# Residual network with two attention layers, convolution, pooling, MLPs and gated FFN

A Trainium2 kernel in raw Bass, and a series of changes to it. Each change is traced through the code, then its result is given.

Weight blocks stream into a ring of `RING` = 4 slots, and each is split into a high part `wh` and a low part `wl`, so that the PE forms a weight product from three matmuls. Tile T accumulates in bank `T % 4` of `PS`; the PE raises `blocks_done` when a block is finished, and `open_tile` makes it wait on `bank_free` before it reuses a bank. The vector and scalar engines read the banks, apply norms, gates, softmax and residual adds, and split the results into `XH` and `XL` for the next phase. On the vector engine, `step` and `sig` attach an increment to an instruction and wait for it before the next one issues, with `chain[0]` counting the increments of `dve`. Dedicated semaphores such as `v_meta_free`, `hvar`, `hsd`, `hexp_done` and `p_out_done` carry the hand-overs between engines in the last attention layer.

## The inputs

The reference program's inputs, by name, type and shape:

~~~text
x: float32 [1, 512, 1024]
positions: int32 [1, 512]
sandwich_gains: float32 [2, 4, 1024]
even_w_in: float32 [1, 1024, 2208]
even_sc_kernel: float32 [1, 3, 512]
even_q_norm: float32 [1, 384]
even_w_uq: float32 [1, 384, 768]
even_kv_norm: float32 [1, 256]
even_w_ukv: float32 [1, 256, 1024]
even_w_out: float32 [1, 1024, 1024]
odd_w_pw1: float32 [1, 1024, 2048]
odd_b_pw1: float32 [1, 2048]
odd_w_dw: float32 [1, 31, 1024]
odd_b_dw: float32 [1, 1024]
odd_ln_g: float32 [1, 1024]
odd_ln_b: float32 [1, 1024]
odd_w_pw2: float32 [1, 1024, 1024]
odd_b_pw2: float32 [1, 1024]
mlp_w1: float32 [2, 1024, 4096]
mlp_w2: float32 [2, 4096, 1024]
meta_tokens_2: float32 [16, 1024]
norm1_w_2: float32 [1, 1024]
w_in_2: float32 [1, 1024, 2056]
b_fgate_2: float32 [1, 8]
q_norm_w_2: float32 [1, 64]
k_norm_w_2: float32 [1, 64]
w_pool_2: float32 [1, 4, 128, 128]
pool_scale_2: float32 [1, 512]
w_out_2: float32 [1, 1024, 1024]
norm2_w_2: float32 [1, 1024]
w_gate_2: float32 [1, 1024, 2816]
w_up_2: float32 [1, 1024, 2816]
w_down_2: float32 [1, 2816, 1024]
~~~

## The kernel

This version passes the check below. Parts that the changes do not touch are left out, as marked.

~~~python
from contextlib import ExitStack
import numpy as np
import concourse.bass as bass
from concourse import mybir
F32 = mybir.dt.float32
F32R = mybir.dt.float32r
I32 = mybir.dt.int32
ALU = mybir.AluOpType
ACT = mybir.ActivationFunctionType
AX = mybir.AxisListType
P = 128
D = 1024
S = 512
KT = D // P
EPS = 1e-6
NEG = -1e30
RING = 4
SLOTS = 8
SCW = 512
QR, KVR, ROPE, HEADS, NOPE, DV = 384, 256, 32, 8, 64, 64
QK = NOPE + ROPE
HALF = ROPE // 2
ROPE_DMAS = 2 * 2 * HEADS
Q_CLEAR = 80
TAPS = 31
PAD = TAPS // 2
PE_TAPS = 12
FF = 4096
CHUNK = 16
NCHUNK = FF // P // CHUNK
META = 16
HD = 64
WINDOWS = (2, 4, 8, 16)
L2 = META + S
DECAY_DMAS = HEADS * 2 * 3
FF2 = 2816
HT2 = FF2 // P
_COLS = [("gains", 64), ("norm1_2", 8), ("norm2_2", 8), ("b_pw1", 16), ("w_dw", 8 * TAPS), ("b_dw", 8),
         ("ln_g", 8), ("ln_b", 8), ("b_pw2", 8), ("sc", 12), ("q_norm", 3), ("kv_norm", 2),
         ("pool_scale", 4), ("q_norm_2", 1), ("k_norm_2", 1), ("b_fgate", 1), ("inv_freq", 1)]
COL, NCOL = {}, 0
for _name, _n in _COLS:
    COL[_name] = NCOL
    NCOL += _n
_PHASES = [("w_in", 19, 19), ("up_q", 3, 6), ("up_kn", 1, 4), ("up_v", 1, 4), ("w_out", 8, 8)]
for _c in range(NCHUNK):
    _PHASES += [(f"mlp0_up{_c}", CHUNK, CHUNK), (f"mlp0_down{_c}", 8 * CHUNK // SLOTS, 8)]
_PHASES += [("pw1", 16 + 2 * KT, 16 + KT), ("pw2", 8, 8)]
for _c in range(NCHUNK):
    _PHASES += [(f"mlp1_up{_c}", CHUNK, CHUNK), (f"mlp1_down{_c}", 8 * CHUNK // SLOTS, 8)]
_PHASES += [("w_in_2", 17, 17), ("pool", 1, 4), ("w_out_2", 8, 8), ("ffn_up", 2 * HT2, 2 * HT2), ("ffn_down", 24, 8)]
BLOCK0, TILE0 = {}, {}
NBLK = NTILE = 0
for _name, _b, _t in _PHASES:
    BLOCK0[_name], TILE0[_name] = NBLK, NTILE
    NBLK += _b
    NTILE += _t
_JOBS = [("meta", 1, D), ("x0", KT, D), ("q_lat", 3, QR), ("kv_lat", 2, KVR), ("m1", KT, D), ("x1", KT, D),
         ("m2", KT, D), ("x2", KT, D), ("ln", KT, D), ("m3", KT, D), ("x3", KT, D), ("m4", KT, D),
         ("x4", KT, D), ("x5", KT, D)]
JOB = {name: i for i, (name, _, _) in enumerate(_JOBS)}
SSQ_ADDS = [sum(t for _, t, _ in _JOBS[:i + 1]) for i in range(len(_JOBS))]
JOB_D = [d for _, _, d in _JOBS]
OPERANDS = ["x0", "x1", "x2", "ln", "x3", "x4", "x5"]
OPN = {name: i for i, name in enumerate(OPERANDS)}
ENTRIES = ["x0", "x1", "x2", "x3", "x4", "x5"]
# ... lines 67 to 71 left out
SQUARES = {name: KT * i for i, name in enumerate(OPERANDS)}
# ... lines 73 to 80 left out
def build(nc, x_t, meta_t, positions, vectors, weights, out_t):
    ctx = ExitStack()
    with ctx:
        def sb(name, shape, dt=F32):
            return ctx.enter_context(nc.sbuf_tensor(name, shape, dt))
        def sem(name):
            return ctx.enter_context(nc.semaphore(name))
        KB = 1024
# ... lines 89 to 92 left out
        X = sb("X", [P, KT, S])
        m_area = sb("m_area", [P, 16 * KB // 4])
        XH = sb("XH", [P, KT, S], F32R)
        XL = sb("XL", [P, KT, S], F32R)
        tmp = sb("tmp", [P, 2, S])
        sqb = sb("sqb", [P, 2, S])
        ssq = sb("ssq", [P, S])
# ... lines 100 to 116 left out
        def at(name, base, off, shape, dt=F32):
            return nc.alloc_sbuf_tensor_at(name, shape, dt, offset=base + off)
        A = nc.lookup_mloc(arena).addr
        MA = nc.lookup_mloc(m_area).addr
        QH = at("QH", A, 0, [P, HEADS, S], F32R)
        QL = at("QL", A, 16 * KB, [P, HEADS, S], F32R)
        KH = at("KH", A, 32 * KB, [P, HEADS, S], F32R)
        KL = at("KL", A, 48 * KB, [P, HEADS, S], F32R)
        VH = at("VH", A, 64 * KB, [P, 4, S], F32R)
        VL = at("VL", A, 72 * KB, [P, 4, S], F32R)
        PH = at("PH", A, 80 * KB, [P, 4, S], F32R)
# ... lines 128 to 130 left out
        LH = at("LH", A, 64 * KB, [P, 5, S], F32R)
        LL = at("LL", A, 74 * KB, [P, 5, S], F32R)
# ... lines 133 to 137 left out
        PL = at("PL", MA, 8 * KB, [P, 4, S], F32R)
        M = at("M", MA, 0, [P, KT, S])
# ... lines 140 to 143 left out
        HH = at("HH", A, 0, [P, HT2, S], F32R)
        HL = at("HL", A, 44 * KB, [P, HT2, S], F32R)
        UW = S + 2 * PAD
        U = at("U", A, 0, [P, 2, UW])
        UH = at("UH", A, 6 * KB, [P, 2, UW], F32R)
        UL = at("UL", A, 12 * KB, [P, 2, UW], F32R)
# ... lines 150 to 155 left out
        K2L = at("K2L", A, 25 * KB, [P, 4, L2], F32R)
        V2H = at("V2H", A, 34 * KB, [P, 5, S], F32R)
        V2L = at("V2L", A, 44 * KB, [P, 5, S], F32R)
        P2H = at("P2H", A, 54 * KB, [P, 5, S], F32R)
        P2L = at("P2L", A, 64 * KB, [P, 5, S], F32R)
        CQ = at("CQ", A, 74 * KB, [P, 2, S], F32R)
        CK = at("CK", A, 78 * KB, [P, 2, L2], F32R)
# ... lines 163 to 171 left out
        PS = ctx.enter_context(nc.psum_tensor("PS", [P, 8, S], F32))
        STAT, RB, HB, META_BANK = 4, 5, 6, 7
        def gain(layer, which, k):
            return vec[:, COL["gains"] + (layer * 4 + which) * KT + k:][:, 0:1]
        def col(name, i=0):
            return vec[:, COL[name] + i:COL[name] + i + 1]
        ENTRY_GAIN = {"x0": lambda k: gain(0, 0, k), "x1": lambda k: gain(0, 2, k), "x2": lambda k: gain(1, 0, k),
                      "x3": lambda k: gain(1, 2, k), "x4": lambda k: col("norm1_2", k), "x5": lambda k: col("norm2_2", k)}
        M_GAIN = {"x1": lambda k: gain(0, 1, k), "x2": lambda k: gain(0, 3, k), "x3": lambda k: gain(1, 1, k),
                  "x4": lambda k: gain(1, 3, k)}
# ... lines 182 to 200 left out
        r2_done = sem("r2_done")
        dve = sem("dve")
        act = sem("act")
        angles = sem("angles")
        trig_done = sem("trig_done")
        meta_split = sem("meta_split")
        lat_done = sem("lat_done")
        rope_done = sem("rope_done")
        kpe_in, qpe_in = sem("kpe_in"), sem("qpe_in")
        ev_hi = sem("ev_hi")
        ev_lo = sem("ev_lo")
        s_done, neg_max, exp_done, p_done = sem("s_done"), sem("neg_max"), sem("exp_done"), sem("p_done")
        t_done, ph_done, pl_done, pv_done = sem("t_done"), sem("ph_done"), sem("pl_done"), sem("pv_done")
        yh_done, yl_done = sem("yh_done"), sem("yl_done")
        hid = sem("hid")
        gate_z, gate_s = sem("gate_z"), sem("gate_s")
        u_done, uh_done, ul_done = sem("u_done"), sem("uh_done"), sem("ul_done")
        sum1_done, mean_done, centred = sem("sum1_done"), sem("mean_done"), sem("centred")
        ln_z, ln_s = sem("ln_z"), sem("ln_s")
        hsq, hstat, hvar, hsd, hexp_done, hb_done = (sem("hsq"), sem("hstat"), sem("hvar"), sem("hsd"),
                                                     sem("hexp_done"), sem("hb_done"))
        v_meta_free = sem("v_meta_free")
        p_out_done = sem("p_out_done")
        fz, fexp, cum_done, decay_in = sem("fz"), sem("fexp"), sem("cum_done"), sem("decay_in")
        pooled_done, pool_h, pool_l = sem("pooled_done"), sem("pool_h"), sem("pool_l")
        out_done = sem("out_done")
        block = ctx.enter_context(nc.Block())
        UNITS = HEADS * 4
        @block.sync
        def _(sp):
            sp.dma_start(vec[:], vectors).then_inc(vec_in, 16)
            sp.dma_start(meta[:], meta_t).then_inc(meta_in, 16)
            sp.dma_start(pos_i[:], positions.broadcast_to((P, S))).then_inc(pos_in, 16)
            for k in range(KT):
                sp.dma_start(X[:, k], x_t[:, k]).then_inc(x_in[k], 16)
                if k in (1, 3, 5):
                    j = k // 2
                    sp.dma_start(raw[:, j], weights[j]).then_inc(raw_in[j], 16)
            sp.dma_start(raw[:, 3], weights[3]).then_inc(raw_in[3], 16)
            with sp.Fori(1, NBLK // RING, 1) as g:
                for j in range(RING):
# ... lines 242 to 251 left out
        def _(pool):
# ... lines 253 to 265 left out
            with pool.Fori(0, NBLK // RING, 1) as g:
                for j in range(RING):
                    pool.wait_ge(w_hi, g * RING + (j + 1))
                    pool.tensor_tensor(wl[:, j], raw[:, j], wh[:, j].bitcast(F32), ALU.subtract).then_inc(w_lo, 1)
            for n in range(NBLK // RING * RING, NBLK):
                pool.wait_ge(w_hi, n + 1)
                pool.tensor_tensor(wl[:, n % RING], raw[:, n % RING], wh[:, n % RING].bitcast(F32),
                                   ALU.subtract).then_inc(w_lo, 1)
        NCONST = 8
        @block.scalar
        def _(sc):
            chain = [0]
            def step(ins):
                chain[0] += 1
                ins.then_inc(act, 1)
                sc.wait_ge(act, chain[0])
            def hi(n):
                if n >= NBLK:
# ... lines 284 to 305 left out
            def root(job):
                sc.wait_ge(var_done, JOB[job] + 1)
                rows = META if job == "meta" else P
                w = 1 if job == "meta" else 4
                sc.activation(sd[0:rows, 0:w], var[0:rows, 0:w], ACT.Sqrt).then_inc(sd_done, 1)
            def keep_r2(entry):
                sc.wait_ge(rb_done, JOB[entry] + 1)
                sc.activation(r2[:], PS[:, RB], ACT.Copy).then_inc(r2_done, 1)
            def operand(entry):
                o = OPN[entry]
                for k in range(KT):
# ... lines 317 to 320 left out
                    else:
                        sc.wait_ge(x_new, KT * (R2N[entry] - 1) + k + 1)
                    sc.activation(XH[:, k], X[:, k], ACT.Copy, scale=ENTRY_GAIN[entry](k)).then_inc(xh, 1)
                    if KT * R2N[entry] + k >= 2:
                        sc.wait_ge(ssq_adds, (SSQ_ADDS[JOB[entry] - 1] + k - 1) if k >= 2 else
                                   SSQ_ADDS[JOB[entry] - 1])
                    sc.activation(sqb[:, k % 2], X[:, k], ACT.Square).then_inc(squares, 1)
            def enter(phase, entry):
                n0 = BLOCK0[phase]
                hi(n0 + 4)
                root(entry)
                hi(n0 + 5)
                keep_r2(entry)
                hi(n0 + 6)
                hi(n0 + 7)
# ... lines 336 to 367 left out
            def ev_copy(dst, src, **kw):
                ev[0] += 1
                sc.activation(dst, src, ACT.Copy, **kw).then_inc(ev_hi, 1)
            def heads_hi(dst, phase, t, done):
                b = (TILE0[phase] + t) % 4
                sc.wait_ge(blocks_done, done)
                ev_copy(dst[0:NOPE, 2 * t], PS[0:NOPE, b])
                ev_copy(dst[NOPE:P, 2 * t + 1], PS[NOPE:P, b])
            nq = BLOCK0["up_q"]
            sc.wait_ge(dve, Q_CLEAR)
            heads_hi(QH, "up_q", 0, nq + 1)
            heads_hi(QH, "up_q", 1, nq + 1)
# ... lines 380 to 395 left out
            def attention(layer, scale):
                U0, H0 = layer * UNITS, layer * HEADS
                for s in range(UNITS + 4):
                    u = s - 2
                    if 0 <= u < UNITS:
                        h, i = divmod(u, 4)
                        if i == 0 and h:
                            sc.wait_ge(pv_done, H0 + h)
                        sc.wait_ge(t_done, U0 + u + 1)
                        q = slice(128 * i, 128 * i + 128)
                        if layer == 0:
                            if u == 0:
                                sc.wait_ge(ev_lo, 12)
                            sc.activation(PH[:, :, q], PS[:, 2 + u % 2].rearrange("p (k q) -> p k q", q=P),
                                          ACT.Copy).then_inc(ph_done, 1)
                        else:
                            sc.activation(P2H[0:META, 4, q], PS[0:META, 5, 0:P], ACT.Copy).then_inc(act, 1)
                            sc.activation(P2H[:, 0:i + 1, q],
                                          PS[:, 4, 0:128 * (i + 1)].rearrange("p (k q) -> p k q", q=P),
                                          ACT.Copy).then_inc(ph_done, 1)
                            chain[0] += 1
                    if s < UNITS:
                        sc.wait_ge(neg_max, U0 + s + 1)
                        c = cols[:, s % 4]
                        if layer == 0:
                            if s >= 4:
                                sc.wait_ge(t_done, U0 + s - 3)
                            sc.activation(prob[:, s % 4], PS[:, s % 2], ACT.Exp, bias=c[:, 1:2], scale=scale,
                                          accum_out=c[:, 2:3]).then_inc(exp_done, 1)
                        else:
                            if s >= 2:
                                sc.wait_ge(t_done, U0 + s - 1)
                            w = 128 * (s % 4 + 1) + META
                            b = 2 * (s % 2)
                            sc.activation(prob2[:, s % 2, 0:w], PS[:, b:b + 2].rearrange("p b n -> p (b n)")[:, 0:w],
                                          ACT.Exp, bias=c[:, 1:2], scale=scale,
                                          accum_out=c[:, 2:3]).then_inc(exp_done, 1)
                    if s >= 6 and (s - 6) % 4 == 0:
                        h = (s - 6) // 4
                        rows = slice(64 * (h % 2), 64 * (h % 2) + 64)
                        sc.wait_ge(pv_done, H0 + h + 1)
                        sc.activation(XH[rows, (4 if layer == 0 else 0) + h // 2], PS[rows, 6 + h % 2],
                                      ACT.Copy).then_inc(yh_done, 1)
# ... lines 439 to 441 left out
            def boundary(entry):
                if entry in M_GAIN:
                    root("m" + entry[1])
                operand(entry)
            def mlp(layer, entry):
                boundary(entry)
                enter(f"mlp{layer}_up0", entry)
                hi_range(BLOCK0[f"mlp{layer}_up0"] + 8, BLOCK0[f"mlp{layer}_up0"] + 64 + 4)
# ... lines 450 to 454 left out
            for i, (kind, j) in enumerate(PW1):
                if kind == "g":
                    sc.wait_ge(gate_z, j + 1)
                    sc.activation(sqb[:, 0], tmp[:, 1], ACT.Sigmoid, bias=col("b_pw1", KT + j)).then_inc(gate_s, 1)
                    sc.wait_ge(u_done, j + 1)
                    if j >= 2:
# ... lines 461 to 472 left out
            for k in range(KT):
                sc.wait_ge(ln_z, k + 1)
                if k >= 2:
                    sc.wait_ge(xl, KT * OPN["ln"] + k - 1)
                sc.activation(sqb[:, k % 2], tmp[:, k % 2], ACT.Silu, bias=col("ln_b", k)).then_inc(ln_s, 1)
                sc.wait_ge(ln_s, k + 1)
                sc.activation(XH[:, k], sqb[:, k % 2], ACT.Copy).then_inc(xh, 1)
            hi_range(BLOCK0["pw2"] + 4, BLOCK0["pw2"] + 8 + 4)
            mlp(1, "x3")
# ... lines 482 to 484 left out
            def head_root(e, keys):
                sc.wait_ge(hvar, e + 1)
                sc.activation(hcol[:, 1, 0:8], hcol[:, 0, 0:8], ACT.Sqrt).then_inc(act if keys else hsd, 1)
                if keys:
                    chain[0] += 1
                    sc.activation(hcol[0:META, 1, 8:10], hcol[0:META, 0, 8:10], ACT.Sqrt).then_inc(hsd, 1)
            for e in range(4):
                head_root(e, False)
# ... lines 493 to 503 left out
            chain[0] += 1
            sc.wait_ge(act, chain[0])
            sc.activation(logf[:, 1], logf[:, 1], ACT.Ln, bias=1.0).then_inc(fexp, 1)
            for e in range(5, 8):
# ... lines 508 to 520 left out
            for i in range(4):
                sc.wait_ge(pooled_done, i + 1)
                sc.wait_ge(blocks_done, n0 + 17)
                sc.activation(XH[:, i], pooled[:, i], ACT.Copy).then_inc(pool_h, 1)
            hi(n0 + 21)
            attention(1, 1.0)
# ... lines 527 to 535 left out
            def silu(pair):
                sc.wait_ge(gate_z, pair + (KT + 1))
                sc.activation(sqb[:, 0], tmp[:, 0], ACT.Silu).then_inc(gate_s, 1)
            silu(0)
            hi(n0 + 7)
# ... lines 541 to 552 left out
        def _(v):
            chain = [0]
            def step(ins):
                chain[0] += 1
                ins.then_inc(dve, 1)
                v.wait_ge(dve, chain[0])
            def sig(ins, s, n):
                ins.then_inc(s, 1)
                v.wait_ge(s, n)
            def tt(out, a, b, op):
                return v.tensor_tensor(out, a, b, op)
            def ts(out, a, s1, op0, s2=None, op1=None):
                if op1 is None:
                    return v.tensor_scalar(out, a, s1, None, op0)
                return v.tensor_scalar(out, a, s1, s2, op0, op1)
            def stt(out, a, s, b, op0, op1):
                return v.scalar_tensor_tensor(out=out, in0=a, scalar=s, in1=b, op0=op0, op1=op1)
            def f(ap):
                return ap.bitcast(F32)
            ssq_n = [0]
            def add_squares(src):
                ssq_n[0] += 1
                sig(tt(ssq[:], ssq[:], src, ALU.add), ssq_adds, ssq_n[0])
            def clear_ssq(job):
                if JOB[job]:
                    v.wait_ge(stat_done, JOB[job])
                step(v.memset(ssq[:], 0.0))
# ... lines 580 to 586 left out
            def operand(entry):
                clear_ssq(entry)
                o, r = OPN[entry], R2N[entry]
                def update(k):
                    if k >= 2:
                        v.wait_ge(x_new, KT * (r - 1) + k - 1)
                    step(stt(tmp[:, k % 2], M[:, k], M_GAIN[entry](k), PS[:, RB], ALU.mult, ALU.mult))
                    tt(X[:, k], X[:, k], tmp[:, k % 2], ALU.add).then_inc(x_new, 1)
                def split(k):
                    v.wait_ge(xh, KT * o + k + 1)
                    stt(XL[:, k], X[:, k], ENTRY_GAIN[entry](k), f(XH[:, k]), ALU.mult, ALU.subtract).then_inc(xl, 1)
                    v.wait_ge(squares, SQUARES[entry] + k + 1)
                    add_squares(sqb[:, k % 2])
# ... lines 600 to 610 left out
            def scaled(dst, T, done, rows=P):
                v.wait_ge(blocks_done, done)
                sig(tt(dst, PS[0:rows, T % 4], r2[0:rows, :], ALU.mult), bank_free, T + 1)
# ... lines 614 to 617 left out
            TWO_PI = (6.28125, 0.0019350051879882812, 3.019916050461616e-07)
# ... lines 619 to 641 left out
            def latent(i, squared):
                scaled(lat[:, i], T0 + i, n0 + i + 1)
                if squared:
                    square_latent(i)
            def square_latent(i):
                step(tt(sqb[:, 0], lat[:, i], lat[:, i], ALU.mult))
                add_squares(sqb[:, 0])
            def norm_latent(i, g):
                step(stt(lat[:, i], lat[:, i], g, PS[:, RB], ALU.mult, ALU.mult))
                step(v.tensor_copy(LH[:, i], lat[:, i]))
                sig(tt(LL[:, i], lat[:, i], f(LH[:, i]), ALU.subtract), lat_done, i + 1)
# ... lines 653 to 710 left out
            lo_n = [0]
            def ev_sub(dst, src, hi_part):
                lo_n[0] += 1
                v.wait_ge(ev_hi, lo_n[0])
                return tt(dst, src, f(hi_part), ALU.subtract)
            def heads_lo(H, L, phase, t):
                T = TILE0[phase] + t
                b = T % 4
                ev_sub(L[0:NOPE, 2 * t], PS[0:NOPE, b], H[0:NOPE, 2 * t]).then_inc(ev_lo, 1)
                ev_sub(L[NOPE:P, 2 * t + 1], PS[NOPE:P, b], H[NOPE:P, 2 * t + 1]).then_inc(bank_free, 1)
            for t in range(4):
                heads_lo(QH, QL, "up_q", t)
            T = TILE0["up_q"] + 4
# ... lines 724 to 729 left out
            for t in range(4):
                ev_sub(VL[:, t], PS[:, (TILE0["up_v"] + t) % 4], VH[:, t]).then_inc(bank_free, 1)
            for t in range(4):
                ev_sub(XL[:, t], y_conv[:, t], XH[:, t]).then_inc(ev_lo, 1)
            def attention(layer, scale):
                U0, H0 = layer * UNITS, layer * HEADS
                for s in range(UNITS + 4):
                    if s < UNITS:
                        c = cols[:, s % 4]
                        v.wait_ge(s_done, U0 + s + 1)
                        if layer == 0:
                            scores = PS[:, s % 2]
                        else:
                            b = 2 * (s % 2)
                            scores = PS[:, b:b + 2].rearrange("p b n -> p (b n)")[:, 0:128 * (s % 4 + 1) + META]
                        step(v.tensor_reduce(c[:, 0:1], scores, AX.X, ALU.max))
                        ts(c[:, 1:2], c[:, 0:1], -scale, ALU.mult).then_inc(neg_max, 1)
                    u = s - 1
                    if 0 <= u < UNITS:
                        c = cols[:, u % 4]
                        v.wait_ge(exp_done, U0 + u + 1)
                        step(v.reciprocal(c[:, 3:4], c[:, 2:3]))
                        p = prob[:, u % 4] if layer == 0 else prob2[:, u % 2, 0:128 * (u % 4 + 1) + META]
                        ts(p, p, c[:, 3:4], ALU.mult).then_inc(p_done, 1)
                    u = s - 2
                    if 0 <= u < UNITS:
                        h, i = divmod(u, 4)
                        q = slice(128 * i, 128 * i + 128)
                        v.wait_ge(ph_done, U0 + u + 1)
                        if layer == 0:
                            if u == 0:
                                v.wait_ge(ev_lo, 12)
                            tt(PL[:, :, q], PS[:, 2 + u % 2].rearrange("p (k q) -> p k q", q=P), f(PH[:, :, q]),
                               ALU.subtract).then_inc(pl_done, 1)
                        else:
                            step(tt(P2L[0:META, 4, q], PS[0:META, 5, 0:P], f(P2H[0:META, 4, q]), ALU.subtract))
                            tt(P2L[:, 0:i + 1, q], PS[:, 4, 0:128 * (i + 1)].rearrange("p (k q) -> p k q", q=P),
                               f(P2H[:, 0:i + 1, q]), ALU.subtract).then_inc(pl_done, 1)
                    if s >= 7 and (s - 7) % 4 == 0:
                        h = (s - 7) // 4
                        rows = slice(64 * (h % 2), 64 * (h % 2) + 64)
                        y = (4 if layer == 0 else 0) + h // 2
                        v.wait_ge(yh_done, H0 + h + 1)
                        tt(XL[rows, y], PS[rows, 6 + h % 2], f(XH[rows, y]), ALU.subtract).then_inc(yl_done, 1)
            attention(0, float(QK) ** -0.5)
            def outputs(phase, job, bias=None):
                clear_ssq(job)
                for m in range(KT):
                    T = TILE0[phase] + m
# ... lines 779 to 787 left out
            def mlp(layer, entry, out_job):
                operand(entry)
                v.wait_ge(r2_done, R2N[entry] + 1)
                for c in range(NCHUNK):
# ... lines 792 to 795 left out
                    with v.Fori(0, CHUNK // 4, 1) as g:
                        for j in range(4):
                            T = g * 4 + (T0 + j)
                            own = g * 8 + (base + 2 * j)
                            v.wait_ge(blocks_done, g * 4 + (n0 + j + 1))
                            tt(tmp[:, 0], PS[:, (T0 + j) % 4], r2[:], ALU.mult).then_inc(bank_free, 1)
                            v.wait_ge(bank_free, T + 1)
                            stt(tmp[:, 1], tmp[:, 0], 0.0, tmp[:, 0], ALU.max, ALU.mult).then_inc(dve, 1)
                            v.wait_ge(dve, own + 1)
                            v.tensor_copy(HH[:, g * 4 + j], tmp[:, 1]).then_inc(dve, 1)
                            v.wait_ge(dve, own + 2)
                            tt(HL[:, g * 4 + j], tmp[:, 1], f(HH[:, g * 4 + j]), ALU.subtract).then_inc(hid, 1)
                            v.wait_ge(hid, g * 4 + (h0 + j + 1))
                    chain[0] += 2 * CHUNK
# ... lines 810 to 815 left out
                    with v.Fori(0, KT // 4, 1) as g:
                        for j in range(4):
# ... lines 818 to 825 left out
                            if last:
                                tt(tmp[:, 0], M[:, m], M[:, m], ALU.mult).then_inc(dve, 1)
                                v.wait_ge(dve, g * 4 + (base + j + 1))
                                tt(ssq[:], ssq[:], tmp[:, 0], ALU.add).then_inc(ssq_adds, 1)
                                v.wait_ge(ssq_adds, g * 4 + (sq0 + j + 1))
                    if last:
# ... lines 832 to 841 left out
            for kind, j in PW1:
                T, done = T0 + PW1_TILE[(kind, j)], n0 + PW1_BLOCK[(kind, j)] + 1
                b = j % 2
                if kind == "a":
                    scaled(tmp[:, 0], T, done)
                elif kind == "g":
                    v.wait_ge(blocks_done, done)
                    tt(tmp[:, 1], PS[:, T % 4], r2[:], ALU.mult).then_inc(gate_z, 1)
                    v.wait_ge(gate_s, j + 1)
                    if j >= 2:
                        v.wait_ge(uh_done, j - 1)
                    sig(stt(U[:, b, PAD:PAD + S], tmp[:, 0], col("b_pw1", j), sqb[:, 0], ALU.add, ALU.mult), u_done, j + 1)
                    v.wait_ge(uh_done, j + 1)
                    if j >= 2:
                        v.wait_ge(blocks_done, n0 + PW1_BLOCK[("c", j - 2)] + 2)
                    tt(UL[:, b], U[:, b], f(UH[:, b]), ALU.subtract).then_inc(ul_done, 1)
                    for t in range(PE_TAPS, TAPS):
                        a = acc[:, b, t % 2]
                        w, src = col("w_dw", j * TAPS + t), U[:, b, t:t + S]
                        if t < PE_TAPS + 2:
                            ins = ts(a, src, w, ALU.mult)
                        else:
                            v.wait_ge(dve, chain[0] - 1)
                            ins = stt(a, src, w, a, ALU.mult, ALU.add)
                        chain[0] += 1
                        ins.then_inc(dve, 1)
                    v.wait_ge(dve, chain[0])
                    sig(tt(acc[:, b, 0], acc[:, b, 0], acc[:, b, 1], ALU.add), bank_free, T + 1)
                else:
                    v.wait_ge(blocks_done, done + 1)
                    sig(stt(conv[:, j], PS[:, T % 4], col("b_dw", j), acc[:, b, 0], ALU.add, ALU.add), bank_free, T + 1)
                    last = tt(sum1[:], sum1[:], conv[:, j], ALU.add)
                    sig(last, sum1_done, 1) if j == KT - 1 else step(last)
            clear_ssq("ln")
            v.wait_ge(mean_done, 1)
# ... lines 877 to 884 left out
            for k in range(KT + 1):
                if k < KT:
                    if k >= 2:
                        v.wait_ge(ln_s, k - 1)
                    stt(tmp[:, k % 2], conv[:, k], col("ln_g", k), PS[:, RB], ALU.mult, ALU.mult).then_inc(ln_z, 1)
                if k:
                    v.wait_ge(xh, KT * OPN["ln"] + k)
                    tt(XL[:, k - 1], sqb[:, (k - 1) % 2], f(XH[:, k - 1]), ALU.subtract).then_inc(xl, 1)
            outputs("pw2", "m3", bias=lambda m: col("b_pw2", m))
            mlp(1, "x3", "m4")
            operand("x4")
            v.wait_ge(r2_done, R2N["x4"] + 1)
            T0, n0 = TILE0["w_in_2"], BLOCK0["w_in_2"]
            def head_in(e, T, done, keys):
                if keys:
                    v.wait_ge(blocks_done, done)
                    step(v.tensor_copy(head_t[:, e % 4, S:L2], PS[:, META_BANK, 0:META]))
                scaled(head_t[:, e % 4, 0:S], T, done)
            def head_squares(e, keys):
                w = L2 if keys else S
                tt(head_q[:, 0:w], head_t[:, e % 4, 0:w], head_t[:, e % 4, 0:w], ALU.mult).then_inc(hsq, 1)
            def head_norm(e, keys):
                v.wait_ge(hstat, e + 1)
                ins = ts(hcol[:, 0, 0:8], PS[:, STAT, 0:8], 1.0 / HD, ALU.mult, EPS, ALU.add)
                if keys:
                    step(ins)
                    ins = ts(hcol[0:META, 0, 8:10], PS[0:META, STAT, 8:10], 1.0 / HD, ALU.mult, EPS, ALU.add)
                ins.then_inc(hvar, 1)
                v.wait_ge(hsd, e + 1)
                step(v.reciprocal(hcol[:, 2, 0:8], hcol[:, 1, 0:8]))
                ins = v.tensor_copy(hexp[:].rearrange("p c (h j) -> p (c h) j", h=2),
                                    hcol[:, 2, 0:8].unsqueeze(2).broadcast_to((P, 8, HD)))
                if keys:
                    step(ins)
                    step(v.reciprocal(hcol[0:META, 2, 8:10], hcol[0:META, 1, 8:10]))
                    ins = v.tensor_copy(meta_x[:].rearrange("p (h j) -> p h j", h=2),
                                        hcol[0:META, 2, 8:10].unsqueeze(2).broadcast_to((META, 2, HD)))
                ins.then_inc(hexp_done, 1)
                v.wait_ge(hb_done, e + 1)
                t = head_t[:, e % 4]
                g = col("k_norm_2" if keys else "q_norm_2")
                step(stt(t[:, 0:S], t[:, 0:S], g, PS[:, HB], ALU.mult, ALU.mult))
                if keys:
                    step(stt(t[:, S:L2], t[:, S:L2], g, PS[:, STAT, 32:32 + META], ALU.mult, ALU.mult))
                    dh, dl, w = K2H[:, e - 4], K2L[:, e - 4], L2
                else:
                    step(ts(t[:, 0:S], t[:, 0:S], float(HD) ** -0.5, ALU.mult))
                    dh, dl, w = Q2H[:, e], Q2L[:, e], S
                step(v.tensor_copy(dh, t[:, 0:w]))
                step(tt(dl, t[:, 0:w], f(dh), ALU.subtract))
            for e in range(4):
                head_in(e, T0 + e, n0 + e + 1, False)
            for e in range(4):
                head_squares(e, False)
                head_norm(e, False)
            for t in range(4):
                T = T0 + 4 + t
                lo_n[0] += 1
                v.wait_ge(ev_hi, lo_n[0])
                sig(stt(V2L[:, t], PS[:, T % 4], rcol[:, JOB["x4"], t:t + 1], f(V2H[:, t]), ALU.mult, ALU.subtract),
                    bank_free, T + 1)
            sig(ev_sub(V2L[0:META, 4], PS[0:META, META_BANK], V2H[0:META, 4]), v_meta_free, 1)
            for e in range(4, 8):
                head_in(e, T0 + 4 + e, n0 + 4 + e + 1, True)
            def log_forget():
                T, done = T0 + 12, n0 + 13
                bias = vec[0:HEADS, COL["b_fgate"]:COL["b_fgate"] + 1]
                v.wait_ge(blocks_done, done)
                step(ts(logf[:, 0, 0:META], PS[0:HEADS, META_BANK, 0:META], bias, ALU.add))
                scaled(logf[:, 0, META:L2], T, done, rows=HEADS)
                step(ts(logf[:, 0, META:L2], logf[:, 0, META:L2], bias, ALU.add))
                sig(stt(logf[:, 1], logf[:, 0], -1.0, logf[:, 0], ALU.mult, ALU.max), fz, 1)
                v.wait_ge(fexp, 1)
                step(stt(logf[:, 2], logf[:, 0], 0.0, logf[:, 1], ALU.min, ALU.subtract))
                step(v.memset(logf[:, 1], 1.0))
                step(v.tensor_tensor_scan(logf[:, 0], logf[:, 1], logf[:, 2], 0.0, ALU.mult, ALU.add))
                step(v.tensor_copy(cum_h[:], logf[:, 0]))
                step(v.memset(f(CQ[:]), -1.0))
                step(v.memset(f(CK[:]), 1.0))
                sig(tt(cum_l[:], logf[:, 0], f(cum_h[:]), ALU.subtract), cum_done, 1)
            def pool_tile(i):
                T, done = T0 + 13 + i, n0 + 14 + i
                v.wait_ge(blocks_done, done)
                step(v.tensor_copy(u2[:, 0:META], PS[:, META_BANK, 0:META]))
                scaled(u2[:, META:L2], T, done)
                src, w = u2, 1
# ... lines 971 to 975 left out
                assert w == WINDOWS[i]
                sig(stt(pooled[:, i], pool_a[:, i % 2, META:L2], 1.0 / w, u2[:, META:L2], ALU.mult, ALU.subtract),
                    pooled_done, i + 1)
            head_squares(4, True)
            head_norm(4, True)
            log_forget()
            for e in range(5, 8):
                head_squares(e, True)
                head_norm(e, True)
                pool_tile(e - 5)
            pool_tile(3)
            for i in range(4):
                v.wait_ge(pool_h, i + 1)
                tt(XL[:, i], pooled[:, i], f(XH[:, i]), ALU.subtract).then_inc(pool_l, 1)
            for i in range(4):
                T = TILE0["pool"] + i
                v.wait_ge(blocks_done, BLOCK0["pool"] + 1)
                sig(ts(tmp[:, 0], PS[:, T % 4], col("pool_scale", i), ALU.mult), bank_free, T + 1)
                step(v.tensor_copy(XH[:, 4 + i], tmp[:, 0]))
                sig(tt(XL[:, 4 + i], tmp[:, 0], f(XH[:, 4 + i]), ALU.subtract), p_out_done, i + 1)
            attention(1, 1.0)
            for m in range(KT):
                T = TILE0["w_out_2"] + m
                v.wait_ge(blocks_done, BLOCK0["w_out_2"] + m + 1)
                tt(X[:, m], X[:, m], PS[:, T % 4], ALU.add).then_inc(bank_free, 1)
            operand("x5")
            v.wait_ge(r2_done, R2N["x5"] + 1)
            T0, n0 = TILE0["ffn_up"], BLOCK0["ffn_up"]
            base, h0 = chain[0], 2 * NCHUNK * CHUNK
            with v.Fori(0, HT2 // 2, 1) as g:
                for j in range(2):
                    T = g * 4 + (T0 + 2 * j)
                    own = g * 4 + (base + 2 * j)
                    p = g * 2 + j
                    v.wait_ge(blocks_done, g * 4 + (n0 + 2 * j + 1))
                    tt(tmp[:, 0], PS[:, (T0 + 2 * j) % 4], r2[:], ALU.mult).then_inc(gate_z, 1)
                    v.wait_ge(blocks_done, g * 4 + (n0 + 2 * j + 2))
                    tt(tmp[:, 1], PS[:, (T0 + 2 * j + 1) % 4], r2[:], ALU.mult).then_inc(bank_free, 1)
                    v.wait_ge(bank_free, T + 1)
                    v.wait_ge(gate_s, p + (KT + 1))
                    tt(tmp[:, 1], tmp[:, 1], sqb[:, 0], ALU.mult).then_inc(bank_free, 1)
                    v.wait_ge(bank_free, T + 2)
                    v.tensor_copy(HH[:, p], tmp[:, 1]).then_inc(dve, 1)
                    v.wait_ge(dve, g * 2 + (base + j + 1))
                    tt(HL[:, p], tmp[:, 1], f(HH[:, p]), ALU.subtract).then_inc(hid, 1)
                    v.wait_ge(hid, p + (h0 + 1))
            chain[0] += HT2
            T0, n0 = TILE0["ffn_down"], BLOCK0["ffn_down"]
            for m in range(KT):
# ... lines 1025 to 1027 left out
        def _(pe):
            def products(out, wa, wb, xa, xb, start, stop):
                pe.matmul(out, wa, xa, start=start, stop=False)
                pe.matmul(out, wa, xb, start=False, stop=False)
                return pe.matmul(out, wb, xa, start=False, stop=stop)
            def weight(n, k):
                return wh[:, n % RING, k], wl[:, n % RING, k]
            def open_block(n):
                pe.wait_ge(w_lo, n + 1)
            def open_tile(T):
                if T >= 4:
                    pe.wait_ge(bank_free, T - 3)
# ... lines 1040 to 1061 left out
            def tile(n, T, hooks={}, meta_out=None):
                open_block(n)
                open_tile(T)
                for k in range(KT):
                    if k in hooks:
                        hooks[k]()
                    ins = products(PS[:, T % 4], *weight(n, k), XH[:, k], XL[:, k], k == 0, k == KT - 1)
                if meta_out is not None:
                    pe.wait_ge(bank_free, meta_out)
# ... lines 1071 to 1088 left out
            def norm_out(job):
                stat(job)
                spread(job)
# ... lines 1092 to 1096 left out
            def spread_kv():
                pe.wait_ge(lat_done, 3)
                spread("kv_lat")
            for t in range(4, 19):
                tile(t, t, hooks.get(t, {}))
            def up(n, slots, T, first, nk):
                open_tile(T)
                for k in range(nk):
                    ins = products(PS[:, T % 4], *weight(n, slots + k), LH[:, first + k], LL[:, first + k],
                                   k == 0, k == nk - 1)
                return ins
# ... lines 1108 to 1129 left out
                def scores0(u):
                    h, i = divmod(u, 4)
                    q = slice(i * P, (i + 1) * P)
                    products(PS[:, u % 2], QH[:, h, q], QL[:, h, q], KH[:, h], KL[:, h], True, True).then_inc(s_done, 1)
# ... lines 1134 to 1275 left out
            for i in range(4):
                n = n0 + 4 + i
                open_block(n)
                for kk in range(2):
# ... lines 1280 to 1283 left out
                    for t in range(4):
                        q = slice(t * P, (t + 1) * P)
                        products(PS[:, (T0 + 4 + t) % 4], XH[:, k, q], XL[:, k, q], *w, k == 0, k == KT - 1)
                    ins = products(PS[0:META, META_BANK], meta_h[:, k], meta_l[:, k], *w, k == 0, k == KT - 1)
                head_spread(i)
                ins.then_inc(blocks_done, 1)
            pe.wait_ge(v_meta_free, 1)
            for i in range(4):
                tile(n0 + 8 + i, T0 + 8 + i, meta_out=T0 + 8 + i)
            for i in range(5):
                hooks = {}
                if i < 4:
                    hooks = {1: lambda e=4 + i: head_stat(e), 7: lambda e=4 + i: head_spread(e)}
                tile(n0 + 12 + i, T0 + 12 + i, hooks, meta_out=T0 + 12 + i)
            n0, T0 = BLOCK0["pool"], TILE0["pool"]
            open_block(n0)
            for i in range(4):
                open_tile(T0 + i)
                pe.wait_ge(pool_h, i + 1)
                pe.wait_ge(pool_l, i + 1)
                ins = products(PS[:, (T0 + i) % 4], *weight(n0, i), XH[:, i], XL[:, i], True, True)
            ins.then_inc(blocks_done, 1)
            pe.wait_ge(p_out_done, 4)
            pe.wait_ge(decay_in, 16 * DECAY_DMAS)
            pe.wait_ge(consts_r, 2)
            attention(1)
            n0, T0 = BLOCK0["w_out_2"], TILE0["w_out_2"]
            pe.wait_ge(yl_done, 2 * HEADS)
            for m in range(KT):
                tile(n0 + m, T0 + m)
            enter("ffn_up", "x5", "x5")
            n0, T0 = BLOCK0["ffn_up"], TILE0["ffn_up"]
            with pe.Fori(1, HT2 // 2, 1) as g:
                for j in range(4):
                    pe.wait_ge(w_lo, g * 4 + (n0 + j + 1))
                    pe.wait_ge(bank_free, g * 4 + (T0 + j - 3))
                    for k in range(KT):
                        ins = products(PS[:, (T0 + j) % 4], *weight(n0 + j, k), XH[:, k], XL[:, k], k == 0, k == KT - 1)
                    ins.then_inc(blocks_done, 1)
            h0 = 2 * NCHUNK * CHUNK
            n0, T0 = BLOCK0["ffn_down"], TILE0["ffn_down"]
# ... lines 1325 to 1335 left out
def _tiles(w, k_tiles, m_tiles):
    full = np.zeros((k_tiles * P, m_tiles * P), w.dtype)
    full[:w.shape[0], :w.shape[1]] = w
    return full.reshape(k_tiles, P, m_tiles, P).transpose(2, 0, 1, 3)
def _pack_weights(even_w_in, even_w_uq, even_w_ukv, even_w_out, mlp_w1, mlp_w2, odd_w_pw1, odd_w_dw, odd_w_pw2,
                  w_in_2, w_pool_2, w_out_2, w_gate_2, w_up_2, w_down_2):
    out = np.zeros((NBLK, P, SLOTS, P), even_w_in.dtype)
    def put(n, slot, tiles):
        out[n, :, slot:slot + len(tiles)] = tiles.transpose(1, 0, 2)
# ... lines 1345 to 1348 left out
    for half in range(2):
        parts.append(np.tile(w[:, rope0 + half * HALF:rope0 + (half + 1) * HALF], (1, HEADS)))
# ... lines 1351 to 1415 left out
def _pack_vectors(v):
    out = np.zeros((P, NCOL), np.float32)
    def put(name, a, at=0):
        out[:a.shape[1], COL[name] + at:COL[name] + at + len(a)] = a.T
# ... lines 1420 to 1432 left out
    put("q_norm_2", np.tile(v["q_norm_w_2"], (1, 2)))
    put("k_norm_2", np.tile(v["k_norm_w_2"], (1, 2)))
    put("b_fgate", v["b_fgate_2"].reshape(1, -1))
    inv = np.float32(1) / np.power(np.float32(10000.0), np.arange(HALF, dtype=np.float32) / np.float32(HALF))
    put("inv_freq", np.tile(inv, P // HALF).reshape(1, P))
    return out
def kernel(**inputs):
# ... lines 1440 to 1452 left out
    args = [nc.dram_tensor(name, a.shape, mybir.dt.from_np(a.dtype), kind="ExternalInput").ap()
            for name, a in arrays.items()]
    out = nc.dram_tensor("out_t", (P, KT, S), F32, kind="ExternalOutput").ap()
# ... lines 1456 to 1460 left out
~~~

## The check

Each version is built for the chip and then run in the instruction-level simulator with its race detector on. The run must end, and the outputs must be finite and agree with the reference within bounds. A version can fail by a data race (a PSUM bank conflict among them), a semaphore race, a deadlock, NaN or inf, wrong values, a read of memory that it has not written, or a refusal by the build. The simulator fills memory that was never written with NaN and refuses most reads of bytes that still belong to an earlier tile.

## Change 1, to the kernel above

This one passes the check and is taken as given; some later changes start from it.

~~~diff
--- before.py
+++ after.py
@@ -219,8 +219,7 @@
         ln_z, ln_s = sem("ln_z"), sem("ln_s")
         hsq, hstat, hvar, hsd, hexp_done, hb_done = (sem("hsq"), sem("hstat"), sem("hvar"), sem("hsd"),
                                                      sem("hexp_done"), sem("hb_done"))
-        v_meta_free = sem("v_meta_free")
-        p_out_done = sem("p_out_done")
+        v_meta_free, p_out_done = sem("v_meta_free"), sem("p_out_done")
         fz, fexp, cum_done, decay_in = sem("fz"), sem("fexp"), sem("cum_done"), sem("decay_in")
         pooled_done, pool_h, pool_l = sem("pooled_done"), sem("pool_h"), sem("pool_l")
         out_done = sem("out_done")
~~~

## Change 2, on top of change 1

~~~diff
--- before.py
+++ after.py
@@ -37,7 +37,7 @@
 HT2 = FF2 // P
 _COLS = [("gains", 64), ("norm1_2", 8), ("norm2_2", 8), ("b_pw1", 16), ("w_dw", 8 * TAPS), ("b_dw", 8),
          ("ln_g", 8), ("ln_b", 8), ("b_pw2", 8), ("sc", 12), ("q_norm", 3), ("kv_norm", 2),
-         ("pool_scale", 4), ("q_norm_2", 1), ("k_norm_2", 1), ("b_fgate", 1), ("inv_freq", 1)]
+         ("pool_scale", 4), ("q_norm_2", 1), ("k_norm_2", 1), ("b_fgate", 1), ("inv_freq", 1), ("zero", 1)]
 COL, NCOL = {}, 0
 for _name, _n in _COLS:
     COL[_name] = NCOL
@@ -942,7 +942,8 @@
                 v.wait_ge(ev_hi, lo_n[0])
                 sig(stt(V2L[:, t], PS[:, T % 4], rcol[:, JOB["x4"], t:t + 1], f(V2H[:, t]), ALU.mult, ALU.subtract),
                     bank_free, T + 1)
-            sig(ev_sub(V2L[0:META, 4], PS[0:META, META_BANK], V2H[0:META, 4]), v_meta_free, 1)
+            step(ev_sub(V2L[0:META, 4], PS[0:META, META_BANK], V2H[0:META, 4]))
+            v.tensor_copy(hcol[:, 0, 8:9], col("zero")).then_inc(v_meta_free, 1)
             for e in range(4, 8):
                 head_in(e, T0 + 4 + e, n0 + 4 + e + 1, True)
             def log_forget():
@@ -1302,7 +1303,7 @@
                 pe.wait_ge(pool_l, i + 1)
                 ins = products(PS[:, (T0 + i) % 4], *weight(n0, i), XH[:, i], XL[:, i], True, True)
             ins.then_inc(blocks_done, 1)
-            pe.wait_ge(p_out_done, 4)
+            pe.wait_ge(p_out_done, 1)
             pe.wait_ge(decay_in, 16 * DECAY_DMAS)
             pe.wait_ge(consts_r, 2)
             attention(1)
~~~

The change adds a `zero` column, signals `v_meta_free` from a new copy into `hcol` behind the stepped `V2L` subtraction, and lowers the PE's `p_out_done` wait from 4 to 1. Two things are to be checked: whether `p_out_done` at 1 implies that all four pool tiles in `PS` are read before `attention(1)` overwrites them, and whether the `hcol` copy is ordered before `head_norm` rewrites that column.

The pool loop raises `p_out_done` once per tile, through `sig(tt(XL[:, 4 + i], ...), p_out_done, i + 1)`, so the count is 1 after `i = 0`. `TILE0["pool"]` is 186, which puts the four tiles in banks 2, 3, 0 and 1. The last `open_tile` there waits for `bank_free` at 186, which covers only tiles 0 to 185. Before `attention(1)` the one wait on the evacuation of these tiles is `pe.wait_ge(p_out_done, 1)`.

The PE can therefore enter `attention(1)` while the vector engine is still at `i = 1`. Unit 0's scores are taken from `PS[:, b:b + 2]` with `b = 0` and width 144, so the PE writes them in bank 0. The `ts` of `i = 2` must still read bank 0, and nothing orders the two. The Trainium skill's page "PSUM — Partial Sum Buffer" calls this a collision, and part of the pool tile can be overwritten before it is read.

The `hcol` copy is ordered: the PE opens block 208 after `pe.wait_ge(v_meta_free, 1)`, and `head_in` for `e = 4` waits for `blocks_done` at 209, ahead of `head_norm(4, True)`.

Verdict: it fails with a data race.

Result: the version failed with a data race.

~~~text
PsumBankConflict: PSUM bank conflict (core 0): DVE READ(PS) and the earlier PE WRITE(PS) both use PSUM bank 0, partitions 0-31, and nothing orders them: the earlier instruction is PE instruction #5842 and engine DVE is only synchronized with PE instructions through #5837. Two engines may not access one 2048-byte PSUM bank within the same 32-partition quadrant at the same time, reads included and whether or not their bytes overlap (here partitions 0-127 on PE and 0-127 on DVE): the bank is one single-ported RAM per partition and the hardware does not arbitrate. On trn2 the NEFF runs to completion and NRT reports TRAINIUM_NC_ERROR_TYPE_PSUM_COLLISION (NRT_EXEC_COMPLETED_WITH_ERR, code 1004), a colliding read can return corrupted data and a colliding Activation or DVE write is mostly dropped; measured for every pairing of a PE write, an Activation read or write and a DVE read or write in one block, clean across quadrants and across banks. Order the two with a semaphore wait, or put them on different banks. (neuron-cc's scheduler fences such pairs, in a pass concourse does not run; Tile serializes the accesses to each PSUM bank.)
[cut]
~~~

## Change 3, on top of change 1

~~~diff
--- before.py
+++ after.py
@@ -37,7 +37,7 @@
 HT2 = FF2 // P
 _COLS = [("gains", 64), ("norm1_2", 8), ("norm2_2", 8), ("b_pw1", 16), ("w_dw", 8 * TAPS), ("b_dw", 8),
          ("ln_g", 8), ("ln_b", 8), ("b_pw2", 8), ("sc", 12), ("q_norm", 3), ("kv_norm", 2),
-         ("pool_scale", 4), ("q_norm_2", 1), ("k_norm_2", 1), ("b_fgate", 1), ("inv_freq", 1)]
+         ("pool_scale", 4), ("q_norm_2", 1), ("k_norm_2", 1), ("b_fgate", 1), ("inv_freq", 1), ("zero", 1)]
 COL, NCOL = {}, 0
 for _name, _n in _COLS:
     COL[_name] = NCOL
@@ -942,7 +942,8 @@
                 v.wait_ge(ev_hi, lo_n[0])
                 sig(stt(V2L[:, t], PS[:, T % 4], rcol[:, JOB["x4"], t:t + 1], f(V2H[:, t]), ALU.mult, ALU.subtract),
                     bank_free, T + 1)
-            sig(ev_sub(V2L[0:META, 4], PS[0:META, META_BANK], V2H[0:META, 4]), v_meta_free, 1)
+            step(ev_sub(V2L[0:META, 4], PS[0:META, META_BANK], V2H[0:META, 4]))
+            v.tensor_copy(hcol[:, 0, 8:9], col("zero")).then_inc(v_meta_free, 1)
             for e in range(4, 8):
                 head_in(e, T0 + 4 + e, n0 + 4 + e + 1, True)
             def log_forget():
@@ -991,7 +992,8 @@
                 v.wait_ge(blocks_done, BLOCK0["pool"] + 1)
                 sig(ts(tmp[:, 0], PS[:, T % 4], col("pool_scale", i), ALU.mult), bank_free, T + 1)
                 step(v.tensor_copy(XH[:, 4 + i], tmp[:, 0]))
-                sig(tt(XL[:, 4 + i], tmp[:, 0], f(XH[:, 4 + i]), ALU.subtract), p_out_done, i + 1)
+                step(tt(XL[:, 4 + i], tmp[:, 0], f(XH[:, 4 + i]), ALU.subtract))
+            sig(v.tensor_copy(hcol[:, 0, 8:9], col("zero")), p_out_done, 1)
             attention(1, 1.0)
             for m in range(KT):
                 T = TILE0["w_out_2"] + m
@@ -1302,7 +1304,7 @@
                 pe.wait_ge(pool_l, i + 1)
                 ins = products(PS[:, (T0 + i) % 4], *weight(n0, i), XH[:, i], XL[:, i], True, True)
             ins.then_inc(blocks_done, 1)
-            pe.wait_ge(p_out_done, 4)
+            pe.wait_ge(p_out_done, 1)
             pe.wait_ge(decay_in, 16 * DECAY_DMAS)
             pe.wait_ge(consts_r, 2)
             attention(1)
~~~

The change adds a `zero` column, signals `v_meta_free` from an `hcol` copy, and signals `p_out_done` once, from another such copy after four stepped pool tiles. Two things are to be checked: whether `p_out_done` at 1 implies that all pool tiles are read from `PS` and written to `XH` and `XL`, and whether both `hcol` copies are ordered against `head_norm` and `head_root` accesses of that column.

Each trip of the pool loop reads its bank under `sig(..., bank_free, T + 1)`, then writes `XH[:, 4 + i]` and `XL[:, 4 + i]` under `step`, and both helpers wait for the instruction they mark. The four trips read banks 2, 3, 0 and 1, with T from 186 to 189. The copy that raises `p_out_done` stands behind the last `step` of the fourth trip, so it issues only after four reads, four `XH` writes and four `XL` writes have completed. One increment meets `pe.wait_ge(p_out_done, 1)`. The added steps raise `chain[0]` and `dve` alike, and the wait on `Q_CLEAR` lies far earlier.

The first `hcol` copy writes `hcol[:, 0, 8:9]`, while `head_norm` and `head_root` for heads 0 to 3 use columns `0:8`. Its increment opens block 208 on the PE, and `head_in` for `e = 4` waits for `blocks_done` at 209 before `head_norm(4, True)` writes that column.

The second copy follows `head_norm(7, True)`. There `v.wait_ge(hsd, e + 1)` waits for the very activation that reads `hcol[0:META, 0, 8:10]`, and that activation waited for `hvar`. Both accesses are finished before the copy.

Verdict: it passes the check.

Result: the version passed the check.

## Change 4, to the kernel above

~~~diff
--- before.py
+++ after.py
@@ -915,8 +915,9 @@
                 ins = v.tensor_copy(hexp[:].rearrange("p c (h j) -> p (c h) j", h=2),
                                     hcol[:, 2, 0:8].unsqueeze(2).broadcast_to((P, 8, HD)))
                 if keys:
-                    step(ins)
                     step(v.reciprocal(hcol[0:META, 2, 8:10], hcol[0:META, 1, 8:10]))
+                    ins.then_inc(dve, 1)
+                    chain[0] += 1
                     ins = v.tensor_copy(meta_x[:].rearrange("p (h j) -> p h j", h=2),
                                         hcol[0:META, 2, 8:10].unsqueeze(2).broadcast_to((META, 2, HD)))
                 ins.then_inc(hexp_done, 1)
~~~

For key heads the change issues the second `hcol` reciprocal without first waiting for the `hexp` copy, whose `dve` increment is attached afterwards. Two things are to be checked: whether the `dve` wait after the reciprocal can pass only once its `hcol[0:META, 2, 8:10]` result has landed for the `meta_x` copy, and whether `hexp_done` still implies that `hexp` is fully written.

Let `chain[0]` be N after `step(v.reciprocal(hcol[:, 2, 0:8], ...))`, with `dve` already waited to N. The `hexp` copy is issued next, then the second reciprocal. `step` raises `chain[0]` to N + 1 and waits for `dve` at N + 1. Afterwards `ins.then_inc(dve, 1)` attaches an increment to the copy too, which was issued before the reciprocal. Two increments are now outstanding in front of a wait for one.

When the `hexp` copy completes, `dve` becomes N + 1 and the wait passes with the reciprocal possibly in flight. The `meta_x` copy then reads `hcol[0:META, 2, 8:10]` with nothing ordering it behind that write. The Trainium skill's page "VectorE: DVE Perf Modes" states that same-engine program order does not make a read after a write safe. This already holds at `e = 4`, the first key head.

`hexp_done` is raised by the `meta_x` copy. In that order of events `hexp` is written in full, but `meta_x` can hold values that the reciprocal never produced. The later total of N + 2 agrees with `chain[0]`, too late for this read.

Verdict: it fails with a data race.

Result: the version failed with a data race.

~~~text
RaceCondition: Single-core race (core 0)
READ(hcol) without proper synchronization with prior op WRITE(hcol) which is DVE instruction #1161, but this READ is only synchronized with DVE instructions through #1160.
Prior Instruction I-4318 : DVE Reciprocal out=[dt.float32@hcol_set+28:[[30, 16], [1, 2]]] in=[dt.float32@hcol_set+18:[[30, 16], [1, 2]]]  update:S[dve]++1
Current Instruction I-4320 : DVE TensorCopy wait:S[dve]>=541 out=[dt.float32@meta_x_set:[[128, 16], [1, 128]]] in=[dt.float32@hcol_set+28:[[30, 16], [1, 2], [0, 64]]]  update:S[hexp_done]++1
~~~

## Change 5, on top of change 3

~~~diff
--- before.py
+++ after.py
@@ -942,8 +942,7 @@
                 v.wait_ge(ev_hi, lo_n[0])
                 sig(stt(V2L[:, t], PS[:, T % 4], rcol[:, JOB["x4"], t:t + 1], f(V2H[:, t]), ALU.mult, ALU.subtract),
                     bank_free, T + 1)
-            step(ev_sub(V2L[0:META, 4], PS[0:META, META_BANK], V2H[0:META, 4]))
-            v.tensor_copy(hcol[:, 0, 8:9], col("zero")).then_inc(v_meta_free, 1)
+            sig(ev_sub(V2L[0:META, 4], PS[0:META, META_BANK], V2H[0:META, 4]), v_meta_free, 1)
             for e in range(4, 8):
                 head_in(e, T0 + 4 + e, n0 + 4 + e + 1, True)
             def log_forget():
~~~

The change drops the stepped `V2L` subtraction and its `hcol` copy, and signals `v_meta_free` from the subtraction itself, with a wait on the vector engine. Two things are to be checked: whether `v_meta_free` at 1 implies that `META_BANK` has been read before the PE rewrites it, and whether every later `dve` wait matches the increments now that one `step` is gone.

`ev_sub` waits for `ev_hi`, then issues the subtraction that reads `PS[0:META, META_BANK]` and writes `V2L[0:META, 4]`. `sig` attaches the single increment of `v_meta_free` to that instruction and makes the vector engine wait for 1. The PE has `pe.wait_ge(v_meta_free, 1)` ahead of `tile(n0 + 8 + i, ..., meta_out=T0 + 8 + i)`, the tiles that refill `META_BANK`. A count of 1 exists only once the subtraction has completed, so its read is over before the PE writes.

`step` adds one to `chain[0]` and one to `dve` together. Removing one call lowers every later target and every later count by the same one. The FFN loop takes `base` from `chain[0]`, makes 11 trips of two increments, and `chain[0] += HT2` adds the same 22. The fixed target `sc.wait_ge(dve, Q_CLEAR)` belongs to `up_q`, before this point.

The removed copy's column 8 is written, within `hcol[0:META, 0, 8:10]`, by `head_norm(4, True)` under `hvar` before `head_root` reads it. The remaining copy, which raises `p_out_done`, follows the wait on `hsd` in `head_norm(7, True)`.

Verdict: it passes the check.

Result: the version passed the check.

## Change 6, on top of change 3

~~~diff
--- before.py
+++ after.py
@@ -914,8 +914,9 @@
                 ins = v.tensor_copy(hexp[:].rearrange("p c (h j) -> p (c h) j", h=2),
                                     hcol[:, 2, 0:8].unsqueeze(2).broadcast_to((P, 8, HD)))
                 if keys:
-                    step(ins)
                     step(v.reciprocal(hcol[0:META, 2, 8:10], hcol[0:META, 1, 8:10]))
+                    ins.then_inc(dve, 1)
+                    chain[0] += 1
                     ins = v.tensor_copy(meta_x[:].rearrange("p (h j) -> p h j", h=2),
                                         hcol[0:META, 2, 8:10].unsqueeze(2).broadcast_to((META, 2, HD)))
                 ins.then_inc(hexp_done, 1)
~~~

In the keys branch of `head_norm` the change moves the `hexp` copy's `dve` increment and `chain` count below the reciprocal's `step`, leaving the copy without its own wait. Two things are to be checked: whether the count that this `step` waits for is reachable only after the reciprocal has written `hcol`, which `meta_x` reads, and whether `hexp` is complete when `hexp_done` is raised.

In the version it starts from, `step(ins)` held the vector engine until the `hexp` copy had raised `dve`. Call the count reached before that copy N. Now the copy and `v.reciprocal(hcol[0:META, 2, 8:10], ...)` issue back to back, and `step` on the reciprocal waits for N + 1. The line `ins.then_inc(dve, 1)` then gives the earlier copy an increment of its own, so the two instructions bring `dve` to N + 2.

N + 1 is therefore met by the copy alone. The vector engine goes on to the `meta_x` copy, which reads `hcol[0:META, 2, 8:10]` while the reciprocal may still be writing it. The Trainium skill's page "VectorE: DVE Perf Modes" measures such unguarded same-engine reads as stale. The added zero copies write `hcol[:, 0, 8:9]`, a different row, and order nothing here.

`hexp_done` rides on the `meta_x` copy. When the `hexp` copy supplies N + 1, `hexp` is complete at that signal, yet `meta_x` is not fit to be used. Raising `chain[0]` to N + 2 afterwards serves only later steps, and the read issues before any of them.

Verdict: it fails with a data race.

Result: the version failed with a data race.

~~~text
RaceCondition: Single-core race (core 0)
READ(hcol) without proper synchronization with prior op WRITE(hcol) which is DVE instruction #1162, but this READ is only synchronized with DVE instructions through #1161.
Prior Instruction I-4319 : DVE Reciprocal out=[dt.float32@hcol_set+28:[[30, 16], [1, 2]]] in=[dt.float32@hcol_set+18:[[30, 16], [1, 2]]]  update:S[dve]++1
Current Instruction I-4321 : DVE TensorCopy wait:S[dve]>=542 out=[dt.float32@meta_x_set:[[128, 16], [1, 128]]] in=[dt.float32@hcol_set+28:[[30, 16], [1, 2], [0, 64]]]  update:S[hexp_done]++1
~~~
